# A change to a kernel

A Trainium2 kernel in raw Bass. Each change is traced through the code before it is run; then its result is given, and at the end why.

## The inputs

From the reference program:

~~~python
D_MODEL = 1024
BATCH = 1
SEQ = 512
DEPTH = 2
GRID_W = 64
CHUNK = 128
EPS = 1e-6
MIX_WIDTH = D_MODEL
RET_HEADS = 8
RET_DH = (MIX_WIDTH // 2) // RET_HEADS
RET_WIDTH = RET_HEADS * RET_DH
ROPE_BASE = 10000.0
NA_HEADS = 8
NA_DH = (MIX_WIDTH // 2) // NA_HEADS
NA_WIDTH = NA_HEADS * NA_DH
NA_WIN_R = 8
NA_WIN_C = 16
NA_QBLK = 16
AB_IN_DIM = 4 * RET_WIDTH + 3 * NA_WIDTH
SSD_INNER = 2 * D_MODEL
SSD_HEADDIM = 64
SSD_HEADS = SSD_INNER // SSD_HEADDIM
SSD_GROUPS = 4
SSD_HPG = SSD_HEADS // SSD_GROUPS
SSD_STATE = 128
SSD_CONV = 5
SSD_XBC = SSD_INNER + 2 * SSD_GROUPS * SSD_STATE
SSD_IN_DIM = SSD_INNER + SSD_XBC + 2 * SSD_HEADS
FFN_DIM = 2816
FFN_CONV = 3
N_EVEN = (DEPTH + 1) // 2
N_ODD = DEPTH // 2
CHUNK_2 = 64
N_MIXERS = 4
N_A = len(range(0, DEPTH, N_MIXERS))
N_B = len(range(1, DEPTH, N_MIXERS))
N_C = len(range(2, DEPTH, N_MIXERS))
N_D = len(range(3, DEPTH, N_MIXERS))
Q_BLOCK = 128
MLA_HEADS = 16
MLA_NOPE = 64
MLA_ROPE = 32
MLA_V = 64
def setup_inputs(seed=0):
    out = dict(first_inputs(seed))
    for name, value in second_inputs(seed + 1).items():
        if name != "x":
            out[name + "_2"] = value
    return out
def setup_inputs(seed=0):
    import zlib
    import numpy as np
    out = dict(_drawn_inputs(seed))
    spreads = {}
    factors = {'c_conv_b': 2.952,
     'norm_mix_2': 6.07,
     'norm_ffn_2': 3.682,
     'mla_q_norm_2': 8.0,
     'mla_kv_norm_2': 8.0,
     'mla_q_gain_2': 8.0,
     'mla_k_gain_2': 8.0,
     'mlstm_head_norm_2': 8.0}
    for name, (base, spread) in spreads.items():
        noise = np.random.default_rng([zlib.crc32(name.encode()), seed]).standard_normal(out[name].shape)
        drawn = base * np.exp(spread * noise) if base else spread * noise
        out[name] = __import__('jax').numpy.asarray(drawn.astype(out[name].dtype))
    for name, factor in factors.items():
        out[name] = (out[name] * factor).astype(out[name].dtype)
    return out
~~~

## The kernel

This version passes the check below. Parts that the changes do not touch are left out, as marked.

~~~python
import math
from contextlib import ExitStack
import numpy as np
import concourse.bass as bass
from concourse import mybir
F32 = mybir.dt.float32
F32R = mybir.dt.float32r
ALU = mybir.AluOpType
ACT = mybir.ActivationFunctionType
AX = mybir.AxisListType
P = 128
SEQ = 512
DM = 1024
KT = DM // P
NT = SEQ // P
EPS = 1e-6
HD = 64
BLOCK = 8 * P
RET_HEADS = 8
NA_HEADS = 8
GRID_W = 64
ROWS = SEQ // GRID_W
WIN_R, WIN_C, QBLK = 8, 16, 16
SPAN = QBLK + WIN_C
FFN_TILES = 2816 // P
SSD_HEADS, SSD_GROUPS = 32, 4
MLA_HEADS, MLA_QK, MLA_NOPE, MLA_ROPE = 16, 96, 64, 32
Q_RANK, KV_RANK = 384, 256
ML_HEADS = 4
GATE_CAP = 15.0
# ... lines 31 to 37 stand in the diff
NEG = -1e30
STREAM = [("ab_in", 28), ("ab_out", 8), ("up0", 44), ("down0", 22), ("c_in", 41), ("c_out", 16),
          ("up1", 44), ("down1", 22), ("mla_d", 6), ("mla_q", 6), ("mla_kv", 4),
          ("mla_o", 8), ("mlp_up0", 32), ("mlp_down0", 32), ("ml_in", 25), ("ml_out", 8),
          ("mlp_up1", 32), ("mlp_down1", 32)]
FIRST = {}
_at = 0
for _name, _n in STREAM:
    FIRST[_name] = _at
    _at += _n
NBLOCKS = _at
COLS = [("mix_pre", 16), ("mix_post", 16), ("ffn_pre", 16), ("ffn_post", 16), ("mix2", 16), ("ffn2", 16),
        ("gn_g", 4), ("lgam", 16), ("cw", 5 * 24), ("cb", 24), ("dskip", 16), ("cnorm", 16),
        ("fw", 2 * 3 * 44), ("fb", 2 * 44), ("qn", 3), ("kvn", 2), ("qgn", 1), ("qgr", 1), ("kgr", 1), ("kgn", 1), ("even32", 1), ("odd32", 1),
        ("bif", 1), ("hnorm", 8), ("dtb", 1), ("alog", 1)]
COL = {}
_at = 0
for _name, _n in COLS:
    COL[_name] = _at
    _at += _n
NCOLS = _at
TABLES = {"base": [("ident", P), ("ones", P)],
          "ab": [("blk64", P), ("centre", P), ("cos", SEQ), ("sin", SEQ), ("dist", WIDE - 1), ("namask", 3 * 256)],
          "step": [("stepF", WIDE), ("stepB", WIDE)],
          "mla": [("mmask", SEQ), ("mcos", SEQ), ("msin", SEQ), ("mrot", P), ("half", P)]}
TABLE_WORDS = {k: sum(n for _, n in v) for k, v in TABLES.items()}
RPB_READ = 48 * 15
def shape_tables():
# ... lines 66 to 68 left out
    def rotation(half, width, first):
        m = np.zeros((P, width), f)
        for c in range(width):
            if c % (2 * half) < half:
                m[first + c + half, c] = -1.0
            else:
                m[first + c - half, c] = 1.0
        return m
    def angles(half, base_row, rows):
        inv = (f(1.0) / (f(10000.0) ** (np.arange(half, dtype=f) / f(half)))).astype(f)
# ... lines 79 to 81 left out
        for r in range(rows):
            c[base_row + r], s[base_row + r] = cos[r % half], sin[r % half]
# ... lines 84 to 96 left out
    t = {"ident": np.eye(P), "ones": np.ones((P, P)),
# ... lines 98 to 102 left out
         "half": p // HD == np.arange(P)[None, :] // HD}
    return {k: np.concatenate([t[n].astype(f) for n, _ in v], 1) for k, v in TABLES.items()}
class At:
# ... lines 106 to 109 left out
    def half(self):
# ... lines 111 to 125 left out
def build(nc, A, stop=None):
    with ExitStack() as ctx:
        sems = {}
        def sem(name):
            if name not in sems:
                sems[name] = ctx.enter_context(nc.semaphore(name))
            return sems[name]
# ... lines 133 to 160 left out
        quarter_lo, _ = place("quarter_lo", 7 * QUARTER, F32R, at=arena_at + MLP_TILES * SEQ + 4 * 2 * QUARTER)
        odd_lo, _ = place("odd_lo", QUARTER, F32R, at=sq_at + QUARTER)
        tok_hi, _ = place("tok_hi", 4 * 2 * QUARTER, F32R, at=arena_at + MLP_TILES * SEQ)
        tok_lo, _ = place("tok_lo", 4 * 2 * QUARTER, F32R, at=m_at)
        ident, ones = base_t[:, 0:P], base_t[:, P:2 * P]
        bank = [ctx.enter_context(nc.psum_tensor(f"bank{i}", [P, SEQ], F32)) for i in range(8)]
# ... lines 167 to 209 left out
        def extra(b):
            return 5 * PAIRS * sum(b >= FIRST[f"mlp_down{f}"] for f in range(2))
# ... lines 212 to 216 left out
        def sp_stream(sp):
# ... lines 218 to 220 left out
            for i in map(At, range(4, 32)):
                sp.wait_ge(sem("w_used"), i.value(1, -3))
# ... lines 223 to 225 left out
            for lo, hi in ((32, rows), (rows, Z0 + 5), (Z0 + 5, Z0 + 18), (Z0 + 18, first_pair(0) + 2)):
# ... lines 227 to 231 left out
                for i in tiles(sp, lo, hi) if lo != Z0 + 5 else map(At, range(lo, hi)):
                    sp.wait_ge(sem("w_used"), i.value(1, -3))
# ... lines 234 to 236 left out
            for f in range(2):
                sp_pairs(sp, f)
                rest = FIRST[f"mlp_down{f}"] + 4
                for i in tiles(sp, rest, NBLOCKS if f else first_pair(1) + 2):
                    sp.wait_ge(sem("w_used"), i.value(1, extra(rest) - 3))
# ... lines 242 to 269 left out
        def dve_split_quarter(dve, i, q):
            at = i % 4 * BLOCK + q * 2 * P
            dve.wait_ge(sem("w_hi"), i + 1)
            ins = dve.tensor_tensor(wlo[:, at:at + 2 * P], wraw[:, at:at + 2 * P], whi[:, at:at + 2 * P], ALU.subtract)
            if q == 3:
                ins.then_inc(sem("w_lo"), 1)
        def dve_split(dve, i):
            if i.base >= NBLOCKS:
                return
            slot = i.base % 4
            dve.wait_ge(sem("w_hi"), i.value(1, 1 + extra(i.base)))
            dve.tensor_tensor(low_home(i), wraw[:, slot * BLOCK:(slot + 1) * BLOCK],
                              whi[:, slot * BLOCK:(slot + 1) * BLOCK], ALU.subtract).then_inc(sem("w_lo"), 1)
        def dve_split_half(dve, i, part):
            at = i.base % 4 * BLOCK + part * (BLOCK // 2)
            dve.wait_ge(sem("w_hi"), i.base + 1)
            ins = dve.tensor_tensor(wlo[:, at:at + BLOCK // 2], wraw[:, at:at + BLOCK // 2], whi[:, at:at + BLOCK // 2],
                                    ALU.subtract)
            if part:
                ins.then_inc(sem("w_lo"), 1)
        def low_home(i):
# ... lines 291 to 297 stand in the diff
            at = (i.base % 4) * BLOCK + c
            return whi[:, at:at + n], low_home(i)[:, c:c + n]
        def three(pe, out, w, a, start, stop):
            (wh, wl), (ah, al) = w, a
            pe.matmul(out, wh, ah, start=start, stop=False)
            pe.matmul(out, wh, al, start=False, stop=False)
            return pe.matmul(out, wl, ah, start=False, stop=stop)
        def hn_parts(k):
            return hnhi[:, k * SEQ:(k + 1) * SEQ], hnlo[:, k * SEQ:(k + 1) * SEQ]
        def act_exp_ln(act):
            act.preload_act_table_set("natural_log_exp_and_others")
        UP_OF = ["ab_in", "up0", "c_in", "up1", "mla_d", "mlp_up0", "ml_in", "mlp_up1"]
        NORM_G = [("mix_pre", 0), ("ffn_pre", 0), ("mix_pre", 8), ("ffn_pre", 8),
                  ("mix2", 0), ("ffn2", 0), ("mix2", 8), ("ffn2", 8)]
        POSTED = (1, 2, 3, 4)
        def act_rsqrt(act, src, dst, scale, eps, done, lo=0, hi=P, power=-0.5):
            act_order(act, act.activation(dst, src, ACT.Ln, bias=const(eps, lo, hi), scale=scale))
            act.activation(dst, dst, ACT.Exp, scale=power).then_inc(sem(done), 1)
        X_PIECES = (0, 2, 4)
        def act_norm(act, n):
            g, g0 = NORM_G[n]
            for m in range(KT):
                if n == 0:
                    if m == 0:
                        act.wait_ge(sem("x_loaded0"), 32)
                    elif m in X_PIECES:
                        act.wait_ge(sem(f"x_loaded{X_PIECES.index(m)}"), 16)
# ... lines 325 to 412 left out
        def pe_up(pe, name, norm, segments, between=None):
# ... lines 414 to 419 left out
            for lo, hi, read, more in segments:
                for m in tiles(pe, max(lo, first), hi):
                    i = m + b0
                    pe.wait_ge(sem("w_lo"), i.value(1, 1 + extra(b0)))
# ... lines 424 to 429 left out
                    mm.then_inc(sem("w_used"), 1)
                    if between and m.r is None:
                        between(pe, m.base)
        def pe_up_first(pe, b0, norm, lags):
            def weights(b):
                pe.wait_ge(sem("w_lo"), b0 + b + 1 + extra(b0))
            for s in range(KT + max(lags[-1], 1)):
                for b, lag in enumerate(lags):
                    if lag:
                        continue
                    if s < KT:
# ... lines 441 to 444 left out
                        (wh, wl), high = w_parts(At(b0 + b), s * P), hn_parts(s)[0]
                        pe.matmul(bank[b][:, :], wh, high, start=s == 0, stop=False)
                        pe.matmul(bank[b][:, :], wl, high, start=False, stop=False)
                for b, lag in enumerate(lags):
# ... lines 449 to 462 left out
                    if k == KT - 1:
                        mm.then_inc(sem("w_used"), 1)
        def wait_up(eng, name, m):
            eng.wait_ge(sem("w_used"), m.value(1, FIRST[name] + 1 + extra(FIRST[name])))
        def act_high(act, name, k):
            src, ready, _ = MIXERS[name]
            ready(act, k)
            if k.base >= 2:
                act.wait_ge(sem("w_used"), k.value(1, FIRST[name] - 1 + extra(FIRST[name])))
# ... lines 472 to 477 left out
        def split_at(name, K, k):
            return k.r is not None or {"c_out": 2, "ml_out": 1}.get(name, 0) <= k.base < K - 1
# ... lines 480 to 487 left out
        def dve_down(dve, name, K, begun):
            b0 = FIRST[name]
            for lo, hi in ((0, 4), (4, K - 2), (K - 2, K)):
                for k in tiles(dve, lo, hi):
                    if lo or k.base >= begun:
                        dve_low_part(dve, name, k)
                    if name == "c_out" and (k.r is not None or k.base < K - 2):
# ... lines 495 to 497 left out
                    if name == "ml_out" and k.r is None and k.base in (1, 3):
                        dve_ml_gate(dve, 2 + k.base // 3)
        def pe_down(pe, name, K, d, free):
# ... lines 501 to 507 left out
            for lo, hi in ((2, last),) if name in FIRST_ROWS else ((0, 1), (1, last)):
                for k in tiles(pe, lo, hi):
                    pe.wait_ge(sem("a_lo"), k.value(1, A0[name] + 1))
                    pe.wait_ge(sem("w_lo"), k.value(1, b0 + 1 + extra(b0)))
# ... lines 512 to 515 left out
                    mm.then_inc(sem("w_used"), 1)
            skew = K - 1 - last
            for s in range(KT + 2 * skew):
                if s in (0, 2 * skew):
                    k = last + (s > 0)
                    pe.wait_ge(sem("a_lo"), A0[name] + k + 1)
                    pe.wait_ge(sem("w_lo"), b0 + k + 1 + extra(b0))
                if skew and s < KT:
                    mm = part(At(K - 2), s)
                    if s == KT - 1:
                        mm.then_inc(sem("w_used"), 1)
                if s >= 2 * skew:
                    m = s - 2 * skew
                    part(At(K - 1), m).then_inc(sem("down_done" if m < KT - 1 else "w_used"), 1)
            if d < 4:
                pe_post(pe, d)
        def pe_down_first(pe, name):
            for k, lo, hi in FIRST_ROWS[name]:
                if name == "c_out" and (k, lo) == (1, 2):
                    pe_ssd_total(pe, 3)
                if name == "ml_out" and (k, lo) == (1, 0):
                    pe_ml_total(pe, 3)
                pe_row(pe, name, k, lo, hi)
        def pe_row(pe, name, k, lo, hi):
            if lo == 0:
                pe.wait_ge(sem("a_lo"), A0[name] + k + 1)
                pe.wait_ge(sem("w_lo"), FIRST[name] + k + 1 + extra(FIRST[name]))
# ... lines 543 to 546 left out
            if hi == KT:
                mm.then_inc(sem("w_used"), 1)
# ... lines 549 to 552 left out
        def wait_down(eng, name, K, d, m):
            if m < KT - 1:
                eng.wait_ge(sem("down_done"), 7 * d + m + 1)
            else:
                eng.wait_ge(sem("w_used"), FIRST[name] + K + extra(FIRST[name]))
# ... lines 558 to 635 left out
        D_OF = {"ab_out": (0, 8), "down0": (1, 22), "c_out": (2, 16), "down1": (3, 22),
                "mla_o": (4, 8), "mlp_down0": (5, 32), "ml_out": (6, 8), "mlp_down1": (7, 32)}
# ... lines 638 to 648 left out
        def act_ffn_up(act, f):
            b0 = FIRST[f"up{f}"]
            for lo, hi in ((0, 4), (4, 40), (40, 44)):
                for m in tiles(act, lo, hi):
# ... lines 653 to 658 left out
                    if m.base >= 4:
                        act.wait_ge(sem("ffn_hidden"), m.half().value(1, 22 * f - 1))
# ... lines 661 to 665 left out
        def dve_ffn_up(dve, f):
            b0 = FIRST[f"up{f}"]
            for lo, hi in ((0, 4), (4, 40), (40, 44)):
                for m in tiles(dve, lo, hi):
# ... lines 670 to 679 left out
                        dve_next(dve, f"up{f}", m)
                    c, u = cbuf(m), ubuf(m)
                    dve.wait_ge(sem("ffn_center"), m.value(1, 44 * f + 1))
                    dve.scalar_tensor_tensor(out=c[:, 1:SEQ], in0=u[:, 0:SEQ - 1], scalar=col("fw", m + 132 * f),
                                             in1=c[:, 1:SEQ], op0=ALU.mult, op1=ALU.add).then_inc(sem("ffn_left"), 1)
                    dve.wait_ge(sem("ffn_left"), m.value(1, 44 * f + 1))
                    dve.scalar_tensor_tensor(out=c[:, 0:SEQ - 1], in0=u[:, 1:SEQ], scalar=col("fw", m + (132 * f + 88)),
                                             in1=c[:, 0:SEQ - 1], op0=ALU.mult, op1=ALU.add).then_inc(sem("ffn_conv"), 1)
                    if m.base % 2 == 1:
                        p = m.half()
                        dve.wait_ge(sem("ffn_conv"), m.value(1, 44 * f + 1))
                        dve.wait_ge(sem("ffn_gelu"), p.value(1, 22 * f + 1))
                        dve.tensor_tensor(tile(p), cbuf(m + -1), c, ALU.mult).then_inc(sem("ffn_hidden"), 1)
        def pe_ffn_up(pe, f, norm):
            pe_up(pe, f"up{f}", norm, [(2, 4, None, 0), (4, 44, "ffn_u", 44 * f - 3)])
        def pair_counts(order):
            return {q: i + 1 for i, q in enumerate(order)}
        def before(*steps):
            return [(q, n) for q, n in steps if 0 <= n < PAIRS]
# ... lines 699 to 707 stand in the diff
            return first_pair(f) + extra(first_pair(f)) + USED[q, n]
        def split(f, q, n):
            return first_pair(f) + extra(first_pair(f)) + SPLIT[q, n]
        def plain_used(f, m):
            return FIRST[f"mlp_up{f}"] + extra(first_pair(f)) + m + 1
        def relu_done(f, m):
            return 32 * f + m + 1
        POOL_SUMS, COPIES, DVE_SUMS = 1 + 4 * PAIRS + MLP_TILES, 5 + 2 * PAIRS, 7 + 2 * PAIRS
        TOKEN_SUMS = ("t3", "t1", "t2", "t4")
        SUM_AT = {"s1": 0, "s2": 1, "s3": 2, "s4": 3}
        def pool_summed(f, q, n):
            return POOL_SUMS * f + 1 + 4 * n + SUM_AT[q] + 1
        def hidden_scaled(f, m):
            return POOL_SUMS * f + 1 + 4 * PAIRS + m + 1
        def z_copied(f, n):
            return COPIES * f + 5 + 2 * n + 1
# ... lines 724 to 734 stand in the diff
            a = TOKEN_AT[t] * 2 * QUARTER
            return slice(a, a + 2 * QUARTER) if k is None else slice(a + k * HALF_N, a + (k + 1) * HALF_N)
        def sum_raw(q):
            return over_a[:, SUM_AT[q] * SEQ:(SUM_AT[q] + 1) * SEQ]
        def block_raw(f, n, q):
            i = first_pair(f) + 2 * n + (q in ("a21", "a22"))
            a = i % 4 * BLOCK + (q in ("a12", "a22")) * QUARTER
            return wraw[:, a:a + QUARTER]
        def wait_block(eng, f, n, second):
# ... lines 744 to 751 stand in the diff
            if q == "a22" and n % 2:
                return odd_lo[:, :]
            a = ("a11", "s1", "a12", "s2", "s3", "s4", "a22").index(q) * QUARTER
            return quarter_lo[:, a:a + QUARTER]
        def pair_bank(n, c):
            return bank[3 * (n % 2) + "xwz".index(c)][:, 0:HALF_N]
        def pair_tile(n, second, half):
            return tile(PLAIN + 2 * n + second)[:, half * HALF_N:(half + 1) * HALF_N]
        def w_copy(n):
            return sq[:, n % 2 * HALF_N:(n % 2 + 1) * HALF_N]
        def sp_pairs(sp, f):
            for i in (first_pair(f) + 2, first_pair(f) + 3):
                sp.wait_ge(sem("w_lo"), i - 3 + extra(i))
# ... lines 765 to 771 stand in the diff
            pool.wait_ge(sem("sum_copied"), COPIES * f + 1)
            pool.wait_ge(sem("norm_added"), 6 + 2 * f)
            b = over_a[:, :].rearrange("p (k s) -> p k s", k=4)
            pool.tensor_tensor(mT[:, token("t1")].rearrange("p (k s) -> p k s", k=4), b[:, :, HALF_N:SEQ], b[:, :, 0:HALF_N],
                               ALU.subtract).then_inc(sem("sum_pool"), 1)
            pool.wait_ge(sem("sum_pool"), POOL_SUMS * f + 1)
            pool.wait_ge(sem("sum_dve"), DVE_SUMS * f + 1)
            for n in range(PAIRS):
                wait_block(pool, f, n, 0)
                wait_block(pool, f, n, 1)
                if n:
                    pool.wait_ge(sem("w_lo"), split(f, "s1", n - 1))
                pool.tensor_tensor(sum_raw("s1"), block_raw(f, n, "a21"), block_raw(f, n, "a22"), ALU.add)\
                    .then_inc(sem("sum_pool"), 1)
                if n:
                    pool.wait_ge(sem("w_lo"), split(f, "s2", n - 1))
                pool.wait_ge(sem("sum_pool"), pool_summed(f, "s1", n))
                pool.tensor_tensor(sum_raw("s2"), sum_raw("s1"), block_raw(f, n, "a11"), ALU.subtract)\
                    .then_inc(sem("sum_pool"), 1)
                if n:
                    pool.wait_ge(sem("w_lo"), split(f, "s3", n - 1))
                pool.tensor_tensor(sum_raw("s3"), block_raw(f, n, "a11"), block_raw(f, n, "a21"), ALU.subtract)\
                    .then_inc(sem("sum_pool"), 1)
                if n:
                    pool.wait_ge(sem("w_lo"), split(f, "s4", n - 1))
                pool.wait_ge(sem("sum_pool"), pool_summed(f, "s2", n))
                pool.tensor_tensor(sum_raw("s4"), block_raw(f, n, "a12"), sum_raw("s2"), ALU.subtract)\
                    .then_inc(sem("sum_pool"), 1)
            pool.wait_ge(sem("norm_rstd"), 6 + 2 * f)
            for m in range(MLP_TILES):
                pool.wait_ge(sem("mlp_hidden"), relu_done(f, m))
                pool.tensor_tensor(tile(m), tile(m), rstd[:, :], ALU.mult).then_inc(sem("sum_pool"), 1)
        def act_mlp_up(act, f):
            name, norm = f"mlp_up{f}", 5 + 2 * f
            g, g0 = NORM_G[norm]
            def hidden_square(m):
                act.wait_ge(sem("mlp_relu"), relu_done(f, m))
                act.activation(tile(m), tile(m), ACT.Square).then_inc(sem("mlp_hidden"), 1)
            def token_high(t):
                if t == "t1":
                    act.wait_ge(sem("sum_pool"), POOL_SUMS * f + 1)
                else:
                    act.wait_ge(sem("sum_dve"), DVE_SUMS * f + {"t3": 1, "t2": 2, "t4": 3}[t])
# ... lines 815 to 821 stand in the diff
                    act.wait_ge(sem("sum_pool"), pool_summed(f, q, n))
                    src = sum_raw(q)
                else:
                    wait_block(act, f, n, q == "a22")
                    src = block_raw(f, n, q)
                act.activation(quarter_hi(f, q, n), src, ACT.Copy).then_inc(sem("w_hi"), 1)
# ... lines 828 to 834 stand in the diff
            def relu_c(n):
                act.wait_ge(sem("sum_dve"), c_summed(f, n))
                act.activation(pair_tile(n, 1, 1), pair_tile(n, 1, 1), ACT.Relu)
            def relu_w(n):
                act.wait_ge(sem("w_used"), used(f, "s4", n))
                act.activation(pair_tile(n, 0, 1), pair_bank(n, "w"), ACT.Relu).then_inc(sem("mlp_relu"), 1)
            def relu_x(n):
                act.wait_ge(sem("w_used"), used(f, "a12", n))
                act.activation(pair_tile(n, 0, 0), pair_bank(n, "x"), ACT.Relu)
            def relu_z(n):
                act.wait_ge(sem("w_used"), used(f, "a22", n))
                act.activation(pair_tile(n, 1, 0), pair_bank(n, "z"), ACT.Relu).then_inc(sem("mlp_relu"), 1)
            def copy_w(n):
                act.wait_ge(sem("w_used"), used(f, "s1", n))
                if n >= 2:
                    act.wait_ge(sem("sum_dve"), c_summed(f, n - 2))
                act.activation(w_copy(n), pair_bank(n, "w"), ACT.Copy).then_inc(sem("sum_copied"), 1)
            for m in range(PLAIN):
                if m == 0:
                    for j in range(KT):
                        act_square(act, j)
                    act_split(act, At(FIRST[name] + 3))
                    for j in range(4):
# ... lines 858 to 889 stand in the diff
                if n:
                    relu_w(n - 1)
                    hidden_square(PLAIN + 2 * (n - 1))
                relu_x(n)
                if n + 1 < PAIRS:
                    high("a12", n + 1)
                else:
                    act_split(act, At(FIRST[f"mlp_down{f}"]))
                if n:
                    relu_z(n - 1)
                if n + 1 < PAIRS:
                    high("a22", n + 1)
                if n:
                    hidden_square(PLAIN + 2 * (n - 1) + 1)
            act.wait_ge(sem("w_lo"), split(f, "s4", PAIRS - 1))
            act_high(act, f"mlp_down{f}", At(0))
            act_high(act, f"mlp_down{f}", At(1))
            act.wait_ge(sem("w_used"), used(f, "s2", PAIRS - 1))
            act_split(act, At(FIRST[f"mlp_down{f}"] + 1))
            relu_c(PAIRS - 1)
            relu_w(PAIRS - 1)
            hidden_square(MLP_TILES - 2)
            relu_z(PAIRS - 1)
            hidden_square(MLP_TILES - 1)
            act.wait_ge(sem("w_used"), used(f, "a22", PAIRS - 1))
        def dve_mlp_up(dve, f):
            name, norm = f"mlp_up{f}", 5 + 2 * f
            g, g0 = NORM_G[norm]
            def tokens(t):
                half = slice(0, HALF_N) if t == "t4" else slice(HALF_N, SEQ)
                if t == "t3":
                    dve.wait_ge(sem("sum_copied"), COPIES * f + 1)
                if t == "t2":
                    dve.wait_ge(sem("sum_pool"), POOL_SUMS * f + 1)
                if t == "t4":
                    dve.wait_ge(sem("sum_dve"), DVE_SUMS * f + 2)
                    dve.wait_ge(sem("norm_sum"), norm + 1)
                for j in range(4):
                    less = over_a[:, j * SEQ + HALF_N:(j + 1) * SEQ] if t == "t3" else mT[:, token("t1" if t == "t2" else "t2", j)]
                    ins = dve.scalar_tensor_tensor(out=mT[:, token(t, j)], in0=xt(4 + j)[:, half], scalar=col(g, g0 + 4 + j),
                                                   in1=less, op0=ALU.mult, op1=ALU.subtract)
                ins.then_inc(sem("sum_dve"), 1)
            def token_lows(t):
                dve.wait_ge(sem("sum_copied"), COPIES * f + 1 + TOKEN_SUMS.index(t) + 1)
                if t == "t1":
                    dve.wait_ge(sem("sum_dve"), DVE_SUMS * f + 2)
                if t == "t2":
                    dve.wait_ge(sem("sum_dve"), DVE_SUMS * f + 3)
# ... lines 938 to 945 stand in the diff
            def sum_w(n):
                dve.wait_ge(sem("w_used"), used(f, "s2", n))
                dve.wait_ge(sem("sum_copied"), w_copied(f, n))
                dve.tensor_tensor(pair_bank(n, "w"), pair_bank(n, "z"), w_copy(n), ALU.add).then_inc(sem("sum_dve"), 1)
            def sum_c(n):
                dve.wait_ge(sem("w_used"), used(f, "s3", n))
                dve.tensor_tensor(pair_tile(n, 1, 1), pair_bank(n, "z"), w_copy(n), ALU.add).then_inc(sem("sum_dve"), 1)
            for m in range(PLAIN):
# ... lines 954 to 960 stand in the diff
                if m == 2:
                    tokens("t2")
                    tokens("t4")
# ... lines 964 to 991 stand in the diff
                    dve_split(dve, At(FIRST[f"mlp_down{f}"]))
                if n + 1 < PAIRS:
                    low("a22", n + 1)
            sum_w(PAIRS - 1)
            dve_low_part(dve, f"mlp_down{f}", At(0))
            sum_c(PAIRS - 1)
            dve_low_part(dve, f"mlp_down{f}", At(1))
            dve_split(dve, At(FIRST[f"mlp_down{f}"] + 1))
        def pe_mlp_up(pe, f, norm):
            pe_up(pe, f"mlp_up{f}", norm, [(2, 4, None, 0), (4, PLAIN, "mlp_relu", 32 * f - 3)])
            def product(q, n, c, start=False):
                pe.wait_ge(sem("w_lo"), split(f, q, n))
                out, hi, lo = pair_bank(n, c), quarter_hi(f, q, n), quarter_low(q, n)
                t = {"s1": "t1", "s2": "t2", "s3": "t3", "a22": "t4"}.get(q)
                if t and n == 0:
                    pe.wait_ge(sem("sum_dve"), token_low(f, t))
                for j in range(4):
                    if t:
                        ah, al = tok_hi[:, token(t, j)], tok_lo[:, token(t, j)]
                    else:
                        half = slice(HALF_N, SEQ) if q == "s4" else slice(0, HALF_N)
                        ah, al = (a[:, half] for a in hn_parts(j if q == "a11" else 4 + j))
                    wh, wl = hi[:, j * P:(j + 1) * P], lo[:, j * P:(j + 1) * P]
                    if start:
                        mm = three(pe, out, (wh, wl), (ah, al), j == 0, j == 3)
                    else:
                        pe.matmul(out, wh, ah, start=False, stop=False, skip_group_check=True)
                        pe.matmul(out, wh, al, start=False, stop=False, skip_group_check=True)
                        mm = pe.matmul(out, wl, ah, start=False, stop=j == 3, skip_group_check=True)
# ... lines 1021 to 1027 stand in the diff
                        pe.wait_ge(sem("mlp_relu"), relu_done(f, 5))
                    product("s1", n, "w", True)
                if n:
                    pe.wait_ge(sem("sum_dve"), w_summed(f, n - 1))
                    product("s3", n - 1, "z")
                    product("s4", n - 1, "w")
                if n < PAIRS:
                    pe.wait_ge(sem("sum_copied"), z_copied(f, n))
                    product("a12", n, "x")
                if n == PAIRS - 1:
                    product("s2", n, "z")
                if n:
                    pe.wait_ge(sem("sum_dve"), c_summed(f, n - 1))
                    product("a22", n - 1, "z")
                if n < PAIRS - 1:
                    product("s2", n, "z")
        def dve_softplus(dve, k, y, t, stages=(0, 1, 2, 3)):
            u, w, c, r, l = t
            if 0 in stages:
# ... lines 1047 to 1073 left out
        def pe_scores(pe, n0, items, n, before):
            before(pe, n)
# ... lines 1076 to 1084 left out
        def pe_softmax(pe, n0, items, soft, turned, turn_banks, first, before, hook, begun, part=None):
# ... lines 1086 to 1108 left out
            for n in range(lo, hi):
                if begun <= n < N:
                    pe_scores(pe, n0, items, n, before)
# ... lines 1112 to 1335 left out
        def act_ret_table(act, h):
            t, dist = ret_table(h), ab["dist"]
            if h == 2:
                act.wait_ge(sem("w_used"), FIRST["ab_in"] + 28)
# ... lines 1340 to 1415 left out
        def na_item(n):
            j, b = divmod(n, 4)
            chunks = [SHIFT.index(KEY0[b]), SHIFT.index(KEY0[b] + P)]
# ... lines 1419 to 1437 left out
        def pool_na_tables(pool):
            pool.wait_ge(sem("tables_loaded"), 16)
            pool.wait_ge(sem("side_loaded"), 16)
            pool.wait_ge(sem("w_used"), FIRST["ab_in"] + 28)
# ... lines 1442 to 1632 left out
        def dve_z(dve, j):
            dve.wait_ge(sem("w_used"), Z0 + j + 1)
# ... lines 1635 to 1756 left out
        def pe_ssd(pe):
# ... lines 1758 to 1773 left out
            def z_rows(j, lo, hi):
                if lo == 0:
                    pe.wait_ge(sem("w_lo"), Z0 + j + 1)
# ... lines 1777 to 1780 left out
                if hi == KT:
                    mm.then_inc(sem("w_used"), 1)
# ... lines 1783 to 1787 left out
            for q in range(2 * SSD_HEADS):
                value(q)
                if q in Z_STEPS:
                    i = Z_STEPS.index(q)
# ... lines 1792 to 1808 left out
        def act_ssd(act):
            def square(j):
# ... lines 1811 to 1813 left out
                elif j:
# ... lines 1815 to 1851 left out
            act_high(act, "c_out", At(0))
            act_high(act, "c_out", At(1))
# ... lines 1854 to 1856 left out
            act_split(act, At(FIRST["c_out"] + 3))
# ... lines 1858 to 1863 left out
        def dve_ssd(dve):
# ... lines 1865 to 1875 left out
            for q in range(64):
# ... lines 1877 to 1885 left out
                if q - 2 in Z_STEPS and Z_STEPS.index(q - 2) % 2 == 1:
                    dve_z(dve, 2 + Z_STEPS.index(q - 2) // 2)
                if q in (36, 38):
                    dve_gained(dve, At(q // 2 - 18))
            dve_low_part(dve, "c_out", At(0))
            skip(15)
            dve_low_part(dve, "c_out", At(1))
            dve_split(dve, At(FIRST["c_out"] + 3))
# ... lines 1894 to 1984 left out
        def dve_latent_norm(dve, i):
            a, b, g, _ = RMS[i]
            if i:
                dve.wait_ge(sem("w_used"), FIRST["mla_d"] + 6)
# ... lines 1989 to 2027 left out
        def wait_proj(eng, i):
            if LAST[i]:
                eng.wait_ge(sem("w_used"), PROJ[i][0] + 1)
            else:
                eng.wait_ge(sem("proj_done"), i + 1 - sum(LAST[:i]))
        def pe_mla_proj(pe):
            def wait_read(i):
# ... lines 2035 to 2037 left out
                elif kind == "q":
                    pe.wait_ge(sem("pair_read"), j + 1)
                elif kind == "k":
# ... lines 2041 to 2043 left out
            def project(i):
                b, c, kt, k0 = PROJ[i]
                pe.wait_ge(sem("w_lo"), b + 1)
# ... lines 2047 to 2050 left out
                elif earlier:
                    wait_read(earlier[-1])
                elif i == 0:
# ... lines 2054 to 2056 left out
                mm.then_inc(sem("w_used" if LAST[i] else "proj_done"), 1)
            def turn_rope(g):
# ... lines 2059 to 2061 left out
                elif g == 1:
                    pe.wait_ge(sem("q_sin"), 1)
                elif g == 2:
# ... lines 2065 to 2072 left out
            def query_sums(p):
# ... lines 2074 to 2076 left out
                for b in range(NT):
                    c = 2 * (4 * p + b)
                    mm = pe.matmul(bank[1][:, c:c + 2], pair_squares(p)[:, b * P:(b + 1) * P],
                                   wide(mla["half"][:, 0:1], [HD, 2]), start=True, stop=True)
                mm.then_inc(sem("head_sum"), 1)
            def key_sums(j):
# ... lines 2083 to 2087 left out
                pe.matmul(bank[6][:, :], mla["half"], pair_squares(8 + j), start=True, stop=True)\
# ... lines 2089 to 2120 left out
        def act_mla_proj(act):
# ... lines 2122 to 2125 left out
            def read(i):
# ... lines 2127 to 2135 left out
                elif kind == "q":
# ... lines 2137 to 2140 left out
                elif kind == "k":
# ... lines 2142 to 2194 left out
        def dve_mla_proj(dve):
            def rope(g):
# ... lines 2197 to 2199 left out
                elif g == 1:
# ... lines 2201 to 2255 left out
        def nothing(eng, n=None):
            pass
        def pe_mla_soft(pe, part):
            def before(pe, n):
                if n == 0:
                    pe.wait_ge(sem("pair_read"), 8)
                    pe.wait_ge(sem("q_built"), 4)
                if n % 4 == 0:
                    pe.wait_ge(sem("head_normed"), n // 4 + 1)
# ... lines 2265 to 2276 left out
            pe_softmax(pe, len(NA_ITEMS), MLA_ITEMS, mla_soft, mla_turned, mla_turn_banks, first, before, hook, 0, part)
# ... lines 2278 to 2465 left out
        def pe_ml(pe):
# ... lines 2467 to 2485 left out
            def gate_rows(j, lo, hi):
                i = FIRST["ml_in"] + ML_O + j
                if lo == 0:
                    pe.wait_ge(sem("w_lo"), i + 1 + extra(i))
# ... lines 2490 to 2492 left out
                if hi == KT:
                    mm.then_inc(sem("w_used"), 1)
# ... lines 2495 to 2516 left out
        def act_ml(act):
            def invert(h):
# ... lines 2519 to 2523 left out
                if h >= 2:
                    act.wait_ge(sem("ml_out"), 2 * (h - 1))
# ... lines 2526 to 2568 left out
            act_high(act, "ml_out", At(0))
            act_high(act, "ml_out", At(1))
# ... lines 2571 to 2574 left out
            act_split(act, At(FIRST["ml_out"] + 2))
            gates(4, 8)
            root(3)
        def dve_ml_gate(dve, h):
            dve.wait_ge(sem("group_rstd"), h + 1 + 4)
            for i in range(2):
# ... lines 2581 to 2584 left out
                dve.tensor_tensor(y, y, tile(16 + 2 * h + i), ALU.mult).then_inc(sem("ml_out"), 1)
        def dve_ml(dve):
# ... lines 2587 to 2607 left out
            for n in range(16):
# ... lines 2609 to 2631 left out
                if n == 14:
                    dve_ml_gate(dve, 1)
                    dve_low_part(dve, "ml_out", At(0))
# ... lines 2635 to 2637 left out
            dve_low_part(dve, "ml_out", At(1))
            dve_next(dve, "ml_in", At(ML_O + 7))
            gate_read(7)
            dve_split(dve, At(FIRST["ml_out"] + 2))
        def ml_ready(eng, k):
            eng.wait_ge(sem("ml_out"), k.value(1, 1))
# ... lines 2644 to 2646 left out
            if m == 0:
                pe.wait_ge(sem("ml_read"), 25)
            if m == 1:
                pe.wait_ge(sem("ml_masked"), 16)
                pe.wait_ge(sem("ml_h"), 6)
                pe.wait_ge(sem("group_rstd"), 3 + 4)
            if m == 5:
                pe.wait_ge(sem("ml_h"), 8)
            if m == 7:
                pe.wait_ge(sem("group_rstd"), 4 + 4)
        def hidden(kind, base):
            def ready(eng, k):
                eng.wait_ge(sem(kind), k.value(1, base + 1))
            return ready
        def hidden_banks(kind, total):
            def free(pe, m):
                if m < 4:
                    pe.wait_ge(sem(kind), total - 3 + m)
            return free
# ... lines 2666 to 2678 stand in the diff
        POST = {0: ("mix_post", 0), 1: ("ffn_post", 0), 2: ("mix_post", 8), 3: ("ffn_post", 8)}
        FIRST_ROWS = {"ab_out": ((0, 4, 6), (1, 4, 6), (0, 6, 8), (1, 6, 8)),
                      "mla_o": ((0, 3, 5), (1, 3, 5), (0, 5, 8), (1, 5, 8)),
                      "c_out": ((0, 0, 7), (1, 0, 2), (1, 2, 6), (0, 7, 8), (1, 6, 7), (1, 7, 8)),
                      "ml_out": ((0, 0, 4), (1, 0, 4), (0, 4, 8), (1, 4, 8))}
        def begun(name):
            return 2
        def act_out(act, name):
            d, K = D_OF[name]
            act_down(act, name, K, begun(name))
            if d < 4:
                act_post(act, name, K, d)
            if d < 7:
                act_norm(act, d + 1)
        def dve_out(dve, name):
            d, K = D_OF[name]
            dve_down(dve, name, K, begun(name))
            if d < 4:
                dve_post(dve, name, K, d, *POST[d])
# ... lines 2698 to 2722 left out
        def _(pool):
# ... lines 2724 to 2744 left out
            pool.wait_ge(sem("w_used"), used(0, "a22", PAIRS - 1))
# ... lines 2746 to 2750 left out
        def _(act):
# ... lines 2752 to 2764 left out
            act_out(act, "c_out")
# ... lines 2766 to 2772 left out
            act_out(act, "mlp_down0")
            act_ml_up(act)
            act_ml(act)
            act_out(act, "ml_out")
            act_mlp_up(act, 1)
            act_out(act, "mlp_down1")
        @block.vector
        def _(dve):
# ... lines 2781 to 2792 left out
            dve_out(dve, "c_out")
# ... lines 2794 to 2799 left out
            dve_out(dve, "mlp_down0")
# ... lines 2801 to 2803 left out
            dve_out(dve, "ml_out")
            dve_mlp_up(dve, 1)
            dve_out(dve, "mlp_down1")
        @block.tensor
        def _(pe):
# ... lines 2809 to 2818 left out
            pe_out(pe, "c_out")
# ... lines 2820 to 2825 left out
            pe_out(pe, "mlp_down0")
            pe_ml_up(pe)
            pe_ml(pe)
            pe_out(pe, "ml_out")
            pe_mlp_up(pe, 1, 7)
            pe_out(pe, "mlp_down1")
def lay_out(inp):
# ... lines 2833 to 2838 left out
    def padded(w, first, total):
        out = np.zeros((w.shape[0], total), w.dtype)
# ... lines 2841 to 2916 left out
~~~

## The check

Each version is built for the chip and then run in the instruction-level simulator with its race detector on. The run must end, and the outputs must be finite and agree with the reference within bounds. A version can fail by a data race, a semaphore race, a deadlock, NaN or inf, wrong values, a read of memory that it has not written, or a refusal by the build. The simulator fills memory that was never written with NaN and refuses most reads of bytes that still belong to an earlier tile.

## Change 1, to the kernel above

~~~diff
--- before.py
+++ after.py
@@ -31,7 +31,7 @@
 FGATE = 32
 NGATE = FGATE + ML_HEADS
 MLP_TILES = 4 * DM // P
-PLAIN = 8
+PLAIN = 6
 PAIRS = (MLP_TILES - PLAIN) // 2
 QUARTER = 4 * P
 WIDE = 897
@@ -291,7 +291,7 @@
             for f in range(2):
                 n = i.base - FIRST[f"mlp_up{f}"] - PLAIN + 2
                 if i.r is None and n in (0, 1):
-                    return quarter_lo[:, (3 + 2 * n) * QUARTER:(5 + 2 * n) * QUARTER]
+                    return quarter_lo[:, 2 * n * QUARTER:(2 * n + 2) * QUARTER]
             at = i.base % 4 * BLOCK
             return wlo[:, at:at + BLOCK]
         def w_parts(i, c, n=P):
@@ -699,9 +699,10 @@
         USED = pair_counts([s for c in range(PAIRS + 1) for s in before(
             ("a11", c), ("s1", c), ("s3", c - 1), ("s4", c - 1), ("a12", c), *((("s2", c), ("a22", c - 1)) if c == PAIRS - 1 else
                                                                            (("a22", c - 1), ("s2", c))))])
-        SPLIT = pair_counts([s for c in range(PAIRS) for s in (before(("a11", 0), ("s1", 0), ("a12", 0)) if c == 0 else [])
-                             + [("s2", c)] + (before(("a22", 0)) if c == 0 else [])
-                             + before(("a11", c + 1), ("s1", c + 1), ("s3", c), ("s4", c), ("a12", c + 1), ("a22", c + 1))])
+        SPLIT = pair_counts([(q, 0) for q in ("a11", "s1", "a22", "a12", "s2", "s3")]
+                            + [("a11", 1), ("s1", 1), ("s4", 0), ("a12", 1), ("a22", 1)]
+                            + [s for c in range(1, PAIRS) for s in [("s2", c)] + before(
+                                ("a11", c + 1), ("s1", c + 1), ("s3", c), ("s4", c), ("a12", c + 1), ("a22", c + 1))])
         def first_pair(f):
             return FIRST[f"mlp_up{f}"] + PLAIN
         def used(f, q, n):
@@ -724,11 +725,11 @@
         def w_copied(f, n):
             return COPIES * f + 5 + 2 * n + 2
         def w_summed(f, n):
-            return DVE_SUMS * f + 7 + 2 * n + 1
+            return DVE_SUMS * f + 7 + (2 * n + 1 if n else 0)
         def c_summed(f, n):
             return DVE_SUMS * f + 7 + 2 * n + 2
         def token_low(f, t):
-            return DVE_SUMS * f + 3 + TOKEN_SUMS.index(t) + 1
+            return DVE_SUMS * f + (8 if t == "t4" else 3 + TOKEN_SUMS.index(t) + 1)
         TOKEN_AT = {"t4": 0, "t3": 1, "t1": 2, "t2": 3}
         HALF_N = SEQ // 2
         def token(t, k=None):
@@ -744,8 +745,8 @@
             i = first_pair(f) + 2 * n + second
             eng.wait_ge(sem(f"w_loaded{i % 4}"), i // 4 * 16 + 16)
         def quarter_hi(f, q, n):
-            freed, half = {"a11": (4, 0), "s1": (4, 1), "a12": (5, 0), "s2": (5, 1), "s3": (6, 0), "s4": (6, 1),
-                           "a22": (7, n % 2)}[q]
+            freed, half = {"a11": (4, 0), "s1": (4, 1), "a12": (5, 0), "s2": (5, 1), "s3": (2, 0), "s4": (2, 1),
+                           "a22": (3, n % 2)}[q]
             a = (FIRST[f"mlp_up{f}"] + freed) % 4 * BLOCK + half * QUARTER
             return whi[:, a:a + QUARTER]
         def quarter_low(q, n):
@@ -765,7 +766,7 @@
                 sp_load(sp, At(i))
             for i in range(first_pair(f) + 4, FIRST[f"mlp_down{f}"] + 4):
                 n = (i - first_pair(f)) // 2 - 2
-                sp.wait_ge(sem("w_lo"), split(f, "a22", n))
+                sp.wait_ge(sem("w_lo"), max(split(f, q, n) for q in ("a11", "a12", "a22")))
                 sp.wait_ge(sem("sum_pool"), pool_summed(f, "s4", n))
                 sp_load(sp, At(i))
         def pool_pairs(pool, f):
@@ -815,7 +816,7 @@
                 act.activation(tok_hi[:, token(t)], mT[:, token(t)], ACT.Copy).then_inc(sem("sum_copied"), 1)
             def high(q, n):
                 if n == 0 or (q, n) == ("a22", 1):
-                    act.wait_ge(sem("w_used"), plain_used(f, {"a11": 4, "s1": 4, "a12": 5, "s2": 5, "s3": 6, "s4": 6, "a22": 7}[q]))
+                    act.wait_ge(sem("w_used"), plain_used(f, {"a11": 4, "s1": 4, "a12": 5, "s2": 5, "s3": 2, "s4": 2, "a22": 3}[q]))
                 else:
                     act.wait_ge(sem("w_used"), used(f, q, n - 2 if q == "a22" else n - 1))
                 if q in SUM_AT:
@@ -828,7 +829,7 @@
             def copy_z(n):
                 act.wait_ge(sem("w_used"), used(f, "a11", n))
                 if n == 0:
-                    act.wait_ge(sem("mlp_relu"), relu_done(f, 6))
+                    act.wait_ge(sem("mlp_relu"), relu_done(f, 2))
                 if n >= 2:
                     act.wait_ge(sem("mlp_relu"), relu_done(f, PLAIN + 2 * (n - 2) + 1))
                 act.activation(pair_bank(n, "z"), pair_bank(n, "x"), ACT.Copy).then_inc(sem("sum_copied"), 1)
@@ -858,32 +859,33 @@
                         ins = act.activation(over_a[:, j * SEQ:(j + 1) * SEQ], xt(j), ACT.Copy, scale=col(g, g0 + j))
                     ins.then_inc(sem("sum_copied"), 1)
                     act_norm_rstd(act, norm, -1.0)
-                elif m <= 5:
+                elif m <= 3:
                     act_next(act, name, At(m))
                 if m == 1:
                     token_high("t3")
                 if m == 2:
                     token_high("t1")
+                if m == 4:
+                    high("a11", 0)
+                    high("s1", 0)
+                    high("a22", 0)
+                if m == 5:
+                    high("a12", 0)
+                    high("s2", 0)
                 hidden_square(m)
-                if m == 4:
+                if m == 3:
                     token_high("t2")
                     token_high("t4")
-                if m == 5:
-                    high("a11", 0)
-                if m == 6:
-                    high("s1", 0)
-                    high("a12", 0)
             for n in range(PAIRS):
-                high("s2", n)
-                if n == 0:
-                    high("a22", 0)
+                high("s2" if n else "s3", n)
                 copy_z(n)
                 if n + 1 < PAIRS:
                     high("a11", n + 1)
                 copy_w(n)
                 if n + 1 < PAIRS:
                     high("s1", n + 1)
-                high("s3", n)
+                if n:
+                    high("s3", n)
                 if n:
                     relu_c(n - 1)
                 high("s4", n)
@@ -938,8 +940,6 @@
                 dve.tensor_tensor(tok_lo[:, token(t)], mT[:, token(t)], tok_hi[:, token(t)], ALU.subtract)\
                     .then_inc(sem("sum_dve"), 1)
             def low(q, n):
-                if n == 0 and q in ("s2", "s3", "s4", "a22"):
-                    dve.wait_ge(sem("w_used"), plain_used(f, PLAIN - 1 if q in ("s4", "a22") else PLAIN - 2))
                 dve.wait_ge(sem("w_hi"), split(f, q, n))
                 src = sum_raw(q) if q in SUM_AT else block_raw(f, n, q)
                 dve.tensor_tensor(quarter_low(q, n), src, quarter_hi(f, q, n), ALU.subtract).then_inc(sem("w_lo"), 1)
@@ -954,7 +954,7 @@
                 if m == 0:
                     dve_first_split(dve, name, norm)
                     tokens("t3")
-                elif m <= 5:
+                elif m <= 3:
                     dve_next(dve, name, At(m))
                 wait_up(dve, name, At(m))
                 dve.tensor_scalar(tile(m), bank[m % 4][:, :], 0.0, None, ALU.max).then_inc(sem("mlp_relu"), 1)
@@ -964,28 +964,30 @@
                 if m == 3:
                     token_lows("t3")
                     token_lows("t1")
-                if m == 5:
+                if m == 4:
                     token_lows("t2")
-                    token_lows("t4")
-                if m == 6:
                     low("a11", 0)
                     low("s1", 0)
+                    low("a22", 0)
             low("a12", 0)
             for n in range(PAIRS):
                 if n > 1:
                     sum_w(n - 1)
                 low("s2", n)
                 if n == 0:
-                    low("a22", 0)
+                    low("s3", 0)
                 if n + 1 < PAIRS:
                     low("a11", n + 1)
                     low("s1", n + 1)
                 if n:
                     sum_c(n - 1)
-                low("s3", n)
-                if n == 0:
+                if n:
+                    low("s3", n)
+                else:
                     sum_w(0)
                 low("s4", n)
+                if n == 0:
+                    token_lows("t4")
                 if n + 1 < PAIRS:
                     low("a12", n + 1)
                 else:
@@ -1021,7 +1023,7 @@
                 mm.then_inc(sem("w_used"), 1)
             for n in range(PAIRS + 1):
                 if n < PAIRS:
-                    pe.wait_ge(sem("mlp_relu"), relu_done(f, (4, 7)[n] if n < 2 else PLAIN + 2 * (n - 2)))
+                    pe.wait_ge(sem("mlp_relu"), relu_done(f, (4, 3)[n] if n < 2 else PLAIN + 2 * (n - 2)))
                     product("a11", n, "x", True)
                 if n < PAIRS:
                     if n == 0:
@@ -2666,13 +2668,13 @@
         def pair_banks(total):
             def free(pe, m):
                 if m < 6:
-                    pe.wait_ge(sem("mlp_relu"), total - {0: 2, 1: 2, 2: 2, 3: 1, 4: 1, 5: 0}[m])
+                    pe.wait_ge(sem("mlp_relu"), total - {3: 2, 4: 2, 5: 2, 0: 1, 1: 1, 2: 0}[m])
             return free
         MIXERS = {"ab_out": (ab_src, ab_ready, ab_free), "c_out": (ssd_src, ssd_ready, ssd_free),
                   "mla_o": (mla_src, mla_ready, mla_banks), "ml_out": (ml_src, ml_ready, ml_banks)}
         BANKS_FREED = {"ab_out": (4, 0, 1, 5, 2, 3, 6, 7), "mla_o": (0, 1, 4, 2, 3, 6, 7, 5),
-                       "c_out": (5, 3, 2, 1, 0, 6, 7, 4), "ml_out": (1, 2, 3, 4, 5, 6, 0, 7), "mlp_down0": (6, 7, 0, 1, 2, 3, 4, 5),
-                       "mlp_down1": (6, 7, 0, 1, 2, 3, 4, 5)}
+                       "c_out": (5, 3, 2, 1, 0, 6, 7, 4), "ml_out": (1, 2, 3, 4, 5, 6, 0, 7), "mlp_down0": (6, 7, 3, 4, 5, 0, 1, 2),
+                       "mlp_down1": (6, 7, 3, 4, 5, 0, 1, 2)}
         for f in range(2):
             MIXERS[f"down{f}"] = (tile, hidden("ffn_hidden", 22 * f), hidden_banks("ffn_u", 44 * (f + 1)))
             MIXERS[f"mlp_down{f}"] = (tile, hidden("sum_pool", hidden_scaled(f, 0) - 1), pair_banks(32 * (f + 1)))
~~~

### Trace

1. Hunks in order, no judgement.
- `PLAIN` 8→6, so `PAIRS` = 13 (was 12). Every count built on them moves.
- `low_home`: the last two plain blocks (now 4 and 5) put their lows in `quarter_lo` quarters 0-1 and 2-3.
- `SPLIT`: new order for pair 0 and the start of pair 1.
- `w_summed(0)` becomes 7 and `token_low(t4)` becomes 8 in `sum_dve`.
- `quarter_hi`: s3/s4 take the `whi` slot of plain 2, a22 that of plain 3.
- `sp_pairs`: waits for the largest of three split counts.
- `high`, `copy_z`: matching waits.
- ACT and DVE loops: highs and lows of pair 0 move into m = 4 and 5, and `token_lows("t4")` moves after `low("s4", 0)`.
- `low`: a `w_used` wait is removed.
- `pe_mlp_up`: (4, 7)→(4, 3).
- `pair_banks`, `BANKS_FREED`: remapped for the mlp_down layers.

2. Constants. Summing `STREAM`, `mlp_up0` starts at 249 and `mlp_up1` at 346. `first_pair` is 255 and 352. Each pair replaces 2 blocks by 7 products, so `extra` = 5*13 = 65 still balances, and 6 + 26 = 32 blocks. `tile(PLAIN+2*n+second)` ends at 6+24+1 = 31, inside `MLP_TILES`.

3. Does ACT's `w_hi` order equal `SPLIT`? ACT at m=4 issues a11, s1, a22 of pair 0, and at m=5 a12, s2. Loop n=0 gives s3(0), a11(1), s1(1), s4(0), a12(1), a22(1). `SPLIT` lists a11 1, s1 2, a22 3, a12 4, s2 5, s3 6, a11(1) 7, s1(1) 8, s4(0) 9, a12(1) 10, a22(1) 11: equal. For n=1 the loop gives s2, a11(2), s1(2), s3, s4, a12(2), a22(2), as the comprehension does. At n=12 only s2, s3, s4 remain, which `before` leaves after dropping c+1=13.

4. DVE's `w_lo` order: m=4 a11, s1, a22; after the loop a12; n=0 s2, s3, a11(1), s1(1), s4, a12(1), a22(1). n=1 gives s2, a11(2), s1(2), s3, s4, a12(2), a22(2). The same list.

5. `sum_dve` counts: tokens t3 1, t2 2, t4 3; lows t3 4, t1 5 (m=3), t2 6 (m=4); `sum_w(0)` 7; low t4 8; `sum_c(0)` 9 at n=1; `sum_w(1)` 10 at n=2; `sum_c(1)` 11. `w_summed(0)`=7, `token_low("t4")`=8, `c_summed(0)`=9, `w_summed(1)`=7+3=10. All agree, up to `DVE_SUMS` = 33 with `sum_c(12)`.

6. `tok_lo` lies at `m_at`, which appears to be `mT` itself, so the t2 low must follow the t4 sum that reads t2. `dve.wait_ge(sem("sum_dve"), DVE_SUMS * f + 3)` holds that. ACT's copies t3, t1, t2, t4 keep `sum_copied` 2-5; t2 and t4 now come after `hidden_square(3)`, before DVE waits for them at m=4.

7. Removed wait in `low`: which bytes did it guard? Old plain 6 and 7 lows sat in quarters 3-6. Now plain 4 holds quarters 0-1 (a11, s1) and plain 5 quarters 2-3 (a12, s2). DVE's write of a11 waits on `w_hi`, whose ACT producer waited on `plain_used` 4; a12 and s2 waited on 5. Quarters 4-6 (s3, s4, a22) hold no plain low. The removal is covered.

8. High slots. Plains 0-5 use slots FIRST+0..3, then +0 and +1 again. Slots of plain 2 and 3 are last used by 2 and 3 themselves, and `high` waits for exactly those. The next writer of a half waits on `used(f, q, n-1)`, or n-2 for a22 with its two halves. mlp_down block 0 lies at FIRST+32, the a11/s1 slot; its `act_split` follows `relu_x(12)`, past a11 and s1 of 12. Block 1 takes the a12/s2 slot after `used(f, "s2", PAIRS - 1)`.

9. Raw blocks. For pair 0, a22 (3) is split before a12 (4), so the old wait for a22 alone would be short; the `max` gives 4. From n=1 on a22 is last. The last load index, mlp_down+3, gives n = 29//2-2 = 12. Pool's readers are covered by s4's count.

10. PSUM banks. Pair 0 uses banks 0, 1, 2. Plain 4 was in bank 0: `relu_done(4)`. Plain 5 in bank 1: the kept wait `relu_done(f, 5)`. Plain 2 in bank 2: `copy_z` waits `relu_done(f, 2)`. Pair 1 uses 3, 4, 5; plain 3 in bank 3: `relu_done(3)`. From n=2 the x bank waits for relu count 7 for `relu_w(0)`, which follows `relu_x(0)` on ACT, whose queue is strict FIFO according to the Trainium skill's tensor-engine page.

11. `mlp_relu` is incremented by DVE for plains and by ACT for pairs. Could ACT's seventh count stand in for a DVE one? `relu_w(0)` follows `used("s4", 0)`, and PE waited for 6 before s1(0). No ambiguity.

12. Deadlock around m=4. DVE stands at `low("s1", 0)` after relu 4. It needs ACT's high, which needs plain 4 used and Pool's s1. Pool needs blocks 255 and 256; their loads need `w_used` at i-3, at most plain 3. PE's plain 5 needs relu 1 and its low, whose split must come at m≤3. `act_next`/`dve_next` are unseen; the bound m≤5 for 8 plains against m≤3 for 6 keeps m ≤ PLAIN-3. ACT at m=5 waits for plain 5 and for Pool's s2, then relu 5, which DVE issues after its m=4 lows. No cycle.

13. Middle: `product("a22", 0)` needs `c_summed(0)` = 9. DVE reaches `sum_c(0)` after lows s2(1), a11(2), s1(2). Those need used(s2,0), used(a11,1), and pair 2 loads at `w_lo` 4 with Pool's s4(0); s1(2)'s high needs used(s1,1). PE does a11(1), s1(1) before that wait, and `used("s3", 0)` precedes it too. Closed.

14. End. The last pair is 12, even: banks 0, 1, 2; pair 11 has 3, 4, 5. The last relus: `relu_z(11)` is total-2, `relu_w(12)` total-1 (after `relu_x(12)`), `relu_z(12)` total. The dictionary {3,4,5: 2, 0,1: 1, 2: 0} fits if its key is the bank, as the old one also requires. a22(12) low now lies in `quarter_lo`, not `odd_lo`, guarded by a22(10) used.

15. `BANKS_FREED` now lists banks 0-2 last, and the next layer's `pe_up_first` starts in `bank[b]`. Its waits (lines 441-444) and the readers of `BANKS_FREED` are left out. `ml_out` already lists bank 0 seventh ahead of another up layer, but that settles nothing unseen. `tiles` lengths also shift by two; odd lengths such as 71 stood before.

16. Weighing: all printed counts, orders and aliases agree. The riskiest new access is `low("s2", 0)` over plain 5's low, closed by `high`'s wait on `plain_used` 5 through `w_hi`. The remaining risk is the unseen bank release into `ml_in`. The forecast is a pass.

Verdict before the run: it passes the check (chance of passing: 79 in 100).

### Result

The version passed the check. It also gave the right result on a Trainium2 chip.

## Why change 1 passed

A near version failed with a data race:

~~~text
PsumBankConflict: PSUM bank conflict (core 0): PE WRITE(bank1) and the earlier Activation READ(bank1) both use PSUM bank 1, partitions 0-31, and nothing orders them: the earlier instruction is Activation instruction #1545 and engine PE is only synchronized with Activation instructions through #1541.
Prior Instruction I-4734 : ACT Activation wait:S[w_used]>=345 out=[dt.float32@arena_63_set+15616:[[24094, 128], [1, 256]]] in=[dt.float32@bank1_set:[[512, 128], [1, 256]], 0, 1, 0] func=ActivationFunctionType.Relu  update:S[mlp_relu]++1
[cut]
~~~

From that version to this one:

~~~diff
--- before.py
+++ after.py
@@ -2669,11 +2669,11 @@
             def free(pe, m):
                 if m < 6:
-                    pe.wait_ge(sem("mlp_relu"), total - {0: 2, 1: 2, 2: 2, 3: 1, 4: 1, 5: 0}[m])
+                    pe.wait_ge(sem("mlp_relu"), total - {3: 2, 4: 2, 5: 2, 0: 1, 1: 1, 2: 0}[m])
             return free
         MIXERS = {"ab_out": (ab_src, ab_ready, ab_free), "c_out": (ssd_src, ssd_ready, ssd_free),
                   "mla_o": (mla_src, mla_ready, mla_banks), "ml_out": (ml_src, ml_ready, ml_banks)}
         BANKS_FREED = {"ab_out": (4, 0, 1, 5, 2, 3, 6, 7), "mla_o": (0, 1, 4, 2, 3, 6, 7, 5),
-                       "c_out": (5, 3, 2, 1, 0, 6, 7, 4), "ml_out": (1, 2, 3, 4, 5, 6, 0, 7), "mlp_down0": (6, 7, 0, 1, 2, 3, 4, 5),
-                       "mlp_down1": (6, 7, 0, 1, 2, 3, 4, 5)}
+                       "c_out": (5, 3, 2, 1, 0, 6, 7, 4), "ml_out": (1, 2, 3, 4, 5, 6, 0, 7), "mlp_down0": (6, 7, 3, 4, 5, 0, 1, 2),
+                       "mlp_down1": (6, 7, 3, 4, 5, 0, 1, 2)}
         for f in range(2):
             MIXERS[f"down{f}"] = (tile, hidden("ffn_hidden", 22 * f), hidden_banks("ffn_u", 44 * (f + 1)))
~~~

Moving `PLAIN` from 8 to 6 turns 12 pairs into 13, so the last pair is now 12, not 11. By `bank[3 * (n % 2) + "xwz".index(c)]` pair 12 uses banks 0, 1, 2, and pair 11 uses banks 3, 4, 5. The final `mlp_relu` counts are `relu_z(11)` total-2, `relu_w(12)` total-1 and `relu_z(12)` total. Banks 3, 4 and 5 are free by total-2, bank 1 at total-1, and bank 2 at total. Bank 0 is free by total-2 as well, because `relu_x(12)` comes before `relu_z(11)` on ACT. `{3: 2, 4: 2, 5: 2, 0: 1, 1: 1, 2: 0}` waits for at least these counts, and for one more than bank 0 needs.

The near version kept the old map, so bank 1 waited only for total-2. Its message shows the pair: PE writes bank 1 while an unordered Relu reads bank 1 with `S[w_used]>=345`. That is `relu_w(12)`: 255 + 90 = 345, and the output offset 15616 = 30*512 + 256 is its half of tile 30. The old map was right with `PLAIN = 8`, where the last pair, 11, was odd and held banks 3, 4, 5.

The deciding rule, that two engines must not touch one PSUM bank and partitions unordered, is in the message and on the PSUM skill page. The new `BANKS_FREED` lists banks 0, 1, 2 last; its readers are left out, and its effect alone was not run.

The trace in hindsight. The forecast was right. Step 14 decided it: it recounted the last relus and matched them to banks 0 to 5. It left open "if its key is the bank", and the message's bank 1 makes that reading likely.

Step 6 is false in "before DVE waits for them at m=4": at m = 4 DVE takes only `token_lows("t2")`; `token_lows("t4")` comes after `low("s4", 0)` in the n = 0 trip. Step 5 had the right place.

Step 15 rested on left-out lines, and so did parts of step 12 (`act_next`, `dve_next`). The pass settles for the simulator that the bank release into `ml_in` is ordered and that no deadlock arises; the right result on the chip is a separate observation.

To carry over. When a change alters the number of alternating pairs, recheck which PSUM banks the last pair holds, and recount for each bank the semaphore value at which its last reader is done, against the next writer's wait.
